# A change to a kernel

A Trainium2 kernel in raw Bass. Each change is traced through the code before it is run; then its result is given, and at the end why.

## The inputs

From the reference program:

~~~python
D_MODEL = 1024
BATCH = 1
SEQ = 512
DEPTH = 1
CHUNK = 64
RWKV_HEADS = 16
RWKV_HEAD_DIM = 64
RWKV_DIM = RWKV_HEADS * RWKV_HEAD_DIM
DECAY_LORA = 64
ICL_LORA = 64
GATE_LORA = 128
RWKV_COLS = 3 * RWKV_DIM + DECAY_LORA + ICL_LORA + GATE_LORA
RWKV_SPLITS = (RWKV_DIM, 2 * RWKV_DIM, 3 * RWKV_DIM, 3 * RWKV_DIM + DECAY_LORA, 3 * RWKV_DIM + DECAY_LORA + ICL_LORA)
GN_EPS = 64e-5
ATT_HQ = 16
ATT_HKV = 4
ATT_GROUP = ATT_HQ // ATT_HKV
ATT_DH = 64
WINDOW = 128
WINDOW_CHUNKS = WINDOW // CHUNK
Q_COLS = ATT_HQ * ATT_DH
KV_COLS = ATT_HKV * ATT_DH
QKV_COLS = Q_COLS + 2 * KV_COLS
N_BRANCH = 2
GATE_COLS = N_BRANCH * D_MODEL
IN_COLS = RWKV_COLS + QKV_COLS + GATE_COLS
D_FF = 2816
CONV_WIDTH = 3
RMS_EPS = 1e-6
NEG_INF = -1e30
kernel_name = 'hybrid_rwkv7_swa_sink_convffn'
_drawn_inputs = setup_inputs
def setup_inputs(seed: int = 0) -> dict:
    key = jax.random.key(seed)
    ks = jax.random.split(key, 32)
    f32 = jnp.float32
    L = DEPTH
    def nrm(k, shape, scale):
        return jax.random.normal(k, shape, f32) * scale
    return {
        'x': nrm(ks[0], (BATCH, SEQ, D_MODEL), 1.0),
        'norm1_g': 1.0 + nrm(ks[1], (L, D_MODEL), 0.05),
        'w_in': nrm(ks[2], (L, D_MODEL, IN_COLS), D_MODEL ** -0.5),
        'rwkv_mu': jax.random.uniform(ks[3], (L, RWKV_COLS), f32),
        'w0': jax.random.uniform(ks[4], (L, RWKV_DIM), f32, -6.0, 0.0),
        'w2': nrm(ks[5], (L, DECAY_LORA, RWKV_DIM), 0.1),
        'a0': nrm(ks[6], (L, RWKV_DIM), 0.5),
        'a2': nrm(ks[7], (L, ICL_LORA, RWKV_DIM), ICL_LORA ** -0.5),
        'g2': nrm(ks[8], (L, GATE_LORA, RWKV_DIM), GATE_LORA ** -0.5),
        'k_k': 0.85 + nrm(ks[9], (L, RWKV_DIM), 0.05),
        'k_a': 1.0 + nrm(ks[10], (L, RWKV_DIM), 0.05),
        'r_k': nrm(ks[11], (L, RWKV_HEADS, RWKV_HEAD_DIM), 0.1),
        'lnx_w': 1.0 + nrm(ks[12], (L, RWKV_DIM), 0.05),
        'lnx_b': nrm(ks[13], (L, RWKV_DIM), 0.02),
        'b_qkv': nrm(ks[14], (L, QKV_COLS), 0.02),
        'attn_sink': nrm(ks[15], (L, ATT_HQ), 1.0),
        'gate_b': nrm(ks[16], (L, GATE_COLS), 0.1),
        'w_proj_a': nrm(ks[17], (L, RWKV_DIM, D_MODEL), RWKV_DIM ** -0.5),
        'w_proj_b': nrm(ks[18], (L, Q_COLS, D_MODEL), Q_COLS ** -0.5),
        'w_out': nrm(ks[19], (L, D_MODEL, D_MODEL), D_MODEL ** -0.5),
        'norm2_g': 1.0 + nrm(ks[20], (L, D_MODEL), 0.05),
        'w_up': nrm(ks[21], (L, D_MODEL, 2 * D_FF), D_MODEL ** -0.5),
        'conv_w': nrm(ks[22], (L, CONV_WIDTH, 2 * D_FF), CONV_WIDTH ** -0.5),
        'conv_b': nrm(ks[23], (L, 2 * D_FF), 0.02),
        'w_down': nrm(ks[24], (L, D_FF, D_MODEL), D_FF ** -0.5),
        'normf_g': 1.0 + nrm(ks[25], (D_MODEL,), 0.05),
    }
def setup_inputs(seed=0):
    import zlib
    import numpy as np
    out = dict(_drawn_inputs(seed))
    spreads = {}
    factors = {'w2': 4.484,
     'k_k': 4.216,
     'k_a': 3.26,
     'lnx_w': 3.757,
     'lnx_b': 8.0,
     'b_qkv': 4.393,
     'attn_sink': 8.0,
     'gate_b': 4.425,
     'conv_b': 4.033}
    for name, (base, spread) in spreads.items():
        noise = np.random.default_rng([zlib.crc32(name.encode()), seed]).standard_normal(out[name].shape)
        drawn = base * np.exp(spread * noise) if base else spread * noise
        out[name] = __import__('jax').numpy.asarray(drawn.astype(out[name].dtype))
    for name, factor in factors.items():
        out[name] = (out[name] * factor).astype(out[name].dtype)
    return out
~~~

## The kernel

This version passes the check below. Parts that the changes do not touch are left out, as marked.

~~~python
from contextlib import ExitStack, contextmanager
import numpy as np
import concourse.bass as bass
from concourse import mybir
F32 = mybir.dt.float32
F32R = mybir.dt.float32r
F16 = mybir.dt.float16
U32 = mybir.dt.uint32
ALU = mybir.AluOpType
ACT = mybir.ActivationFunctionType
AX = mybir.AxisListType.X
P = 128
T = 512
D = 1024
KT = D // P
NT = T // P
C = 128
HD = 64
PAIRS = 8
DFF = 2816
FT = DFF // P
RW = 3328
QKV = 1536
AC = 64
# ... lines 25 to 30 left out
N_DOWN = N_UP + 2 * FT
N_END = N_DOWN + 3 * KT
DOWN_K = (8, 8, FT - 16)
PARAMS, N_PAR = {}, 0
# ... lines 35 to 40 left out
class Chain:
    def __init__(self, eng, sem):
        self.eng, self.sem, self.base, self.k = eng, sem, 0, 0
    def __call__(self, ins):
        self.k += 1
        ins.then_inc(self.sem, 1)
        self.eng.wait_ge(self.sem, self.base + self.k)
# ... lines 48 to 54 left out
        self.base, self.k = start + count * per, 0
def build(nc, x, norm1_g, w_in, rwkv_mu, w0, w2, a0, a2, g2, k_k, k_a, r_k, lnx_w, lnx_b,
          b_qkv, attn_sink, gate_b, w_proj_a, w_proj_b, w_out, norm2_g, w_up, conv_w,
          conv_b, w_down, normf_g, out):
    with ExitStack() as ctx:
        def sb(name, shape, dt=F32):
            return ctx.enter_context(nc.sbuf_tensor(name, shape, dt))
        def sem(name):
# ... lines 63 to 71 stand in the diff
        notstart = sb("notstart", [P, T])
        notfirst = sb("notfirst", [P, AC * 9])
        par = sb("par", [P, N_PAR])
        col = {name: par[:, o:o + n] for name, (o, n) in PARAMS.items()}
        omu = sb("omu", [P, 26])
        whalf = sb("whalf", [P, KT])
        ahalf = sb("ahalf", [P, KT])
        eps_col = sb("eps_col", [P, 2])
# ... lines 80 to 87 stand in the diff
        wlo = sb("wlo", [P, HL, KT, P], F32R)
        stat = sb("stat", [P, 16])
        carrier = sb("carrier", [P, 8])
        spare = sb("spare", [P, 1])
        arena_bytes = (nc.sbuf_top - nc.sbuf_base - 64) // 32 * 32
        arena = sb("arena", [P, arena_bytes // 4])
        base = nc.lookup_mloc(arena).addr
# ... lines 95 to 97 left out
        def at(off, name, shape, dt=F32):
# ... lines 99 to 102 left out
            def take(name, shape, dt=F32):
                t = at(place[0], name, shape, dt)
                place[0] += size(shape, dt)
                assert place[0] <= end, name
                return t
            return take
        XHL, ZR, QR, KVR = 0, 32 * K, 80 * K, 96 * K
# ... lines 110 to 115 left out
        kb = at(KVR, "kb", [P, 2, AC + T])
        vb = at(KVR + 2 * (T + AC) * 4, "vb", [P, 2, AC + T])
        xt = at(ZR, "xt", [P, NT, D])
        junk = at(QR, "junk", [P, D])
# ... lines 120 to 126 stand in the diff
        pt = take("pt", [P, 8, P])
        mx = take("mx", [P, 8])
# ... lines 129 to 131 left out
        PREP = WR + 15 * K + 128
        mixed = at(PREP, "mixed", [P, 2, T])
        take = taker(PREP, arena_bytes)
# ... lines 135 to 139 left out
        bp = take("bp", [P, T])
        kp = take("kp", [P, T])
        shared = PREP + 20 * K + 32
        assert shared >= PREP + 4 * (3 * T + NT * (C + 1) + 4 * NT * C + 2 * T)
        take = taker(shared, arena_bytes)
# ... lines 145 to 149 left out
        take = taker(shared, shared + 10 * K)
        ysq = take("ysq", [P, T])
        n1, v1, n2, yy = (take(name, [P, NT, 2, C], F16) for name in ("n1", "v1", "n2", "yy"))
        take = taker(QR, KVR)
# ... lines 154 to 161 left out
        take = taker(KVR, PREP)
        gb = take("gb", [P, NT, 2, 2 * C])
        gst = take("gst", [P, 2, T])
        xx = take("xx", [P, NT, 2, C], F16)
        ysb = take("ysb", [P, T])
# ... lines 167 to 194 left out
        ps = [ctx.enter_context(nc.psum_tensor(f"ps{b}", [P, T], F32)) for b in range(8)]
# ... lines 196 to 201 left out
        consts = sem("consts")
# ... lines 203 to 218 left out
        cleared = sem("cleared")
# ... lines 220 to 222 left out
        win_in = sem("win_in")
        scores_ps = sem("scores_ps")
# ... lines 225 to 234 left out
        pair_done = sem("pair_done")
        lora_ps = sem("lora_ps")
# ... lines 237 to 250 left out
        g_ready = sem("g_ready")
        tok_ps = sem("tok_ps")
# ... lines 253 to 269 left out
        u_ps = sem("u_ps")
        u_ready = sem("u_ready")
# ... lines 272 to 281 stand in the diff
        rstd_ps = sem("rstd_ps")
        bonus_ps = sem("bonus_ps")
# ... lines 284 to 321 left out
        def flat(ap):
            return ap.rearrange("p a b -> p (a b)")
# ... lines 324 to 331 left out
        def _(sp):
            def load(n, b, pieces, reuse=True):
                if reuse:
                    sp.wait_ge(w_lo, n - 3)
                for dst, src in pieces:
                    sp.dma_start(dst, src).then_inc(loaded[b], 16)
# ... lines 338 to 386 left out
            with sp.Fori(0, FT // 2) as i:
                for u in range(4):
                    b = (2 + u) % RAW
                    src = w_up_v[:, :, (u % 2) * DFF:][:, :, bass.ts(i * 2 + u // 2, P)]
                    load(i * 4 + N_UP + u, b, by_k(b, src))
            with sp.Fori(0, 2) as i:
                for u in range(12):
                    b = (2 + u) % RAW
                    m, s = divmod(u, 3)
                    src = w_down_v[:, 8 * s:8 * s + DOWN_K[s], bass.ts(i * 4 + m, P)]
# ... lines 397 to 404 left out
        def _(pool):
            chain = Chain(pool, pool_chain)
            def diagonal(t, value):
                chain(pool.memset(t[:, :], 0.0))
                chain(pool.affine_select(out=t[:, :], in_=t[:, :], compare_op=ALU.not_equal,
                                         fill=value, base=0, pattern=[[-1, P]],
                                         channel_multiplier=1))
            diagonal(ident, 1.0)
            pool.wait_ge(pool_chain, chain.k)
            pool.memset(eps_col[:, 0:1], 1e-6).then_inc(consts, 1)
# ... lines 415 to 419 left out
            for i in range(3):
                src = conv_w[0][i].rearrange("(n p) -> n p", p=P)
                dst = rows[(i % 2) * 44:(i % 2) * 44 + 44, 1 + i // 2, :]
                pool.dma_start(dst, src).then_inc(rows_in_pool, 16)
            pool.dma_start(rows[44:88, 2, :], conv_b[0].rearrange("(n p) -> n p", p=P))\
# ... lines 425 to 437 stand in the diff
            sv = attn_sink[0].rearrange("(half g ii b) -> b g ii half", half=2, g=2, ii=2)
            for b in range(2):
                for u in range(4):
                    g, ii = divmod(u, 2)
                    src = sv[b][g][ii:ii + 1].to_broadcast([HD, 2])
                    pool.dma_start(sink[b * HD:(b + 1) * HD, 2 * u:2 * u + 2], src,
# ... lines 444 to 456 stand in the diff
                                         compare_op=op, fill=0.0, base=0, pattern=[[1, C]],
                                         channel_multiplier=-1))
            chain(pool.memset(level_mask[:, :, :], 0.0))
            for lv in range(LEVELS):
# ... lines 461 to 464 left out
                chain(pool.affine_select(out=view, in_=view, compare_op=ALU.is_ge, fill=0.0,
                                         base=-m, pattern=[[-2 * m, n], [0, m]],
                                         channel_multiplier=1))
                chain(pool.affine_select(out=view, in_=view, compare_op=ALU.is_ge, fill=0.0,
                                         base=2 * m - 1, pattern=[[2 * m, n], [0, m]],
                                         channel_multiplier=-1))
            chain(pool.memset(notstart[:, :], 1.0))
            pool.memset(notstart[:, :].rearrange("p (j t) -> p j t", t=C)[:, :, 0:1], 0.0)\
                .then_inc(consts, 1)
            def attention_out(c):
                pool.wait_ge(o_done, c + 1)
                cols = slice(c * AC, (c + 1) * AC)
                pool.dma_start(attn[:, :, cols], q[:, :, cols]).then_inc(q_stored, 16)
# ... lines 478 to 484 left out
            def bonus_product(n):
                pool.wait_ge(kmod_ready, n + 1)
                pool.tensor_tensor(z[:, n + 8, :], z[:, n, :], kmod[:, :], ALU.mult)\
                    .then_inc(rk_product, 1)
            def attention_back(i):
                pool.wait_ge(pair_done, (2, 4, 6, 8)[i])
                pool.dma_start(qb[:, 2 * i:2 * i + 2, :], attn[:, 2 * i:2 * i + 2, :])\
# ... lines 492 to 500 stand in the diff
            bonus_product(0)
            pool.wait_ge(q_stored, 16 * 8)
            pool.memset(vp[:, :, 1:3, :], 0.0)
            pool.memset(up[:, 1:3, :], 0.0)
            pool.memset(zp[:, 1:3, :], 0.0).then_inc(cleared, 1)
# ... lines 506 to 516 left out
            for u in range(2):
                pool.wait_ge(gate_stored[u], 16 * PAIRS)
# ... lines 519 to 521 left out
            pool.wait_ge(ops_ready, PAIRS)
# ... lines 523 to 529 left out
            for m in range(2):
                pool.dma_start(xblk[:, m], x_v[:, :, bass.ts(m, P)]).then_inc(xblk_in[m], 16)
# ... lines 532 to 540 left out
        def _(act):
            chain = Chain(act, act_chain)
            def split(n, b, hb, first=False):
# ... lines 544 to 546 left out
                act.activation(flat(whi[:, hb]), flat(raw[:, b]), ACT.Copy).then_inc(w_hi, 1)
# ... lines 548 to 554 left out
            act.wait_ge(consts, 1)
# ... lines 556 to 563 left out
            act.activation(par[:, :], ps[7][:, 0:N_PAR], ACT.Copy).then_inc(par_ready, 1)
# ... lines 565 to 567 left out
            for k in range(KT):
                act.wait_ge(x_t, k + 1)
                act.activation(xh[:, k, :], ps[2 + k % 4][:, :], ACT.Copy,
                               scale=col["g1"][:, k:k + 1]).then_inc(xh_ready, 1)
            def keep(dst, n, bank, mt):
                act.wait_ge(slot_done, n + 1)
                act.activation(dst, ps[bank][:, :], ACT.Copy, scale=omu[:, mt:mt + 1] if
                               isinstance(mt, int) else omu[:, bass.ds(mt, 1)]).then_inc(half_read, 1)
            act.wait_ge(consts, 2)
            act.wait_ge(par_ready, 2)
            split(2, 2, 0)
            keep(mixed[:, 0, :], 0, 0, 24)
# ... lines 580 to 587 stand in the diff
                act.activation(dst, ps[bank][:, :], func, bias=bias).then_inc(ps_free, 1)
            oq = PARAMS["bq"][0]
# ... lines 590 to 596 left out
            for u in range(4):
                n = N_QKV + 8 + u
                split(n + 2, u % RAW, u % 2)
                biased((kb, vb)[u // 2][:, u % 2, AC:], n, u % 2, ACT.Identity,
# ... lines 601 to 610 stand in the diff
            def values_back(c):
                act.wait_ge(vtok_ps, c + 1)
                act.activation(vtok[:, :, 0:4:3, :],
                               ps[4][:, 0:2 * P].rearrange("p (g h v) -> p g h v", g=2, h=2),
                               ACT.Copy).then_inc(vtok_ready, 1)
# ... lines 616 to 621 left out
            def pcol(name, n):
                o = PARAMS[name][0] + n
                return par[:, o:o + 1]
# ... lines 625 to 627 left out
            def key_norm(n, bank=6):
                act.wait_ge(ss_ps, n + 1)
                act.activation(knorm[:, :], ps[bank][:, 0:2 * NT], ACT.Sqrt).then_inc(norm_ready, 1)
            def key_norm_back(n, bank=6):
                act.wait_ge(kn_ps, n + 1)
                act.activation(kqn[:, :], ps[bank][:, :], ACT.Copy).then_inc(kqn_ready, 1)
            def decay_tanh(n, bank=4):
                act.wait_ge(lora_ps, n * 2 + 1)
                act.activation(t0[:, :], ps[bank][:, :], ACT.Tanh, scale=0.5,
                               bias=whalf[:, n:n + 1]).then_inc(tanh_ready, 1)
            def rate_tanh(n, bank=5):
                act.wait_ge(lora_ps, n * 2 + 2)
                act.activation(t1[:, :], ps[bank][:, :], ACT.Tanh, scale=0.5,
                               bias=ahalf[:, n:n + 1]).then_inc(tanh_ready, 1)
            def exponentials_of(n):
# ... lines 643 to 645 left out
                act.activation(e[:, :, 0:1], cum[:, :, C // 2 - 1:C // 2], ACT.Exp, scale=-1.0)
# ... lines 647 to 658 stand in the diff
                    .then_inc(std_ready, 1)
# ... lines 660 to 666 left out
                split(n, n % RAW, n % HL)
# ... lines 668 to 675 stand in the diff
                act.activation(n1[:, :, :, :], gb[:, :, :, 0:C], ACT.Copy).then_inc(n1_ready, 1)
            def hi_part(dst, src, i):
                act.activation(flat(dst[:, 2 * i:2 * i + 2]), flat(src[:, 2 * i:2 * i + 2]),
                               ACT.Copy).then_inc(yh_ready, 1)
            def group(t, g):
                return t[:, 2 * g:2 * g + 2].rearrange("p j h t -> p (j h t)")
            def invert(n, d, following):
                def transposed(lv):
                    for g in range(2):
                        act.wait_ge(x_ps, n * (2 * LEVELS) + (2 * lv + g + 1))
                        dst, src = group(xx, g), ps[2 * g + 1][:, :]
                        if lv:
                            dst, src = high_half(dst, lv), high_half(src, lv)
                        act.activation(dst, src, ACT.Copy).then_inc(x_ready, 1)
                for lv in range(LEVELS):
                    if lv:
                        transposed(lv - 1)
# ... lines 693 to 700 stand in the diff
                    if lv == 3 and following:
                        key_norm(n + 1)
# ... lines 703 to 712 stand in the diff
                    act.activation(v1[:, 2 * g:2 * g + 2].rearrange("p j h t -> p (j h t)"),
                                   ps[2 * g][:, :], ACT.Copy).then_inc(r_ready, 1)
                if following:
# ... lines 716 to 724 left out
            for t in range(24):
# ... lines 726 to 749 left out
                if t == 22:
                    act.wait_ge(consts, 3)
# ... lines 752 to 763 left out
            for n in range(1, PAIRS):
                following = n < PAIRS - 1
                weights(N_GATE + 2 * n)
                if not following:
# ... lines 768 to 776 stand in the diff
                if following:
                    key_square(n + 1)
                invert(n, n - 1, following)
            gate_tile(2 * PAIRS - 1)
            weights(N_PROJ)
# ... lines 782 to 788 stand in the diff
            hi_part(yah, z, 3)
# ... lines 790 to 819 left out
            for k in range(KT):
                act.wait_ge(xs_ready, k + 1)
                act.activation(xnh[:, k, :], sq1[:, k % 2, :], ACT.Copy,
                               scale=col["gn2"][:, k:k + 1]).then_inc(xnh_ready, 1)
            with act.Fori(0, FT // 2) as i:
                for u in range(4):
# ... lines 826 to 828 left out
                    c, half = (cg, cv)[u % 2], (u % 2) * FT
                    act.activation(c[:, :], ps[u % 2][:, :], ACT.Identity,
                                   scale=par[:, bass.ds(j + (PARAMS["cw2"][0] + half), 1)],
# ... lines 832 to 864 left out
        def _(dve):
            chain = Chain(dve, dve_chain)
            def split(n, b, hb):
                dve.wait_ge(w_hi, n + 1)
                dve.tensor_tensor(flat(wlo[:, hb]), flat(raw[:, b]), flat(whi[:, hb]).bitcast(F32),
                                  ALU.subtract).then_inc(w_lo, 1)
            def lo_part(dst, src, hi, s, k):
                dve.tensor_tensor(dst, src, hi.bitcast(F32), ALU.subtract).then_inc(s, k)
# ... lines 873 to 898 left out
            shift(mixed[:, 1, :], 1, 1, 25)
            with dve.Fori(0, 3) as i:
                for u in range(4):
# ... lines 902 to 908 stand in the diff
                                             mask, ALU.add)
                chain(last)
                chain(dve.tensor_reduce(mx[:, :], sc[:, :, :], AX, ALU.max))
                chain(dve.tensor_tensor(mx[:, :], mx[:, :], sink[:, :], ALU.max))
                dve.tensor_scalar(nmx[:, :], mx[:, :], -1.0, None, ALU.mult)
                dve.tensor_tensor(es[:, :], sink[:, :], mx[:, :], ALU.subtract)\
# ... lines 915 to 922 left out
            def pcol(name, n):
                o = PARAMS[name][0] + n
                return par[:, o:o + 1]
# ... lines 926 to 929 left out
            def decays(n):
# ... lines 931 to 934 left out
                dve.tensor_tensor(chunks(t0[:, :]), chunks(wcum[:, :]),
                                  chunks(wcum[:, :])[:, :, C // 2 - 1:C // 2].to_broadcast(
                                      [P, NT, C]), ALU.subtract).then_inc(rel_ready, 1)
            def prepare(n):
# ... lines 939 to 966 left out
                def k_hat():
                    dve.tensor_tensor(kp[:, :], kmod[:, :], ei[:, :], ALU.mult)\
                        .then_inc(ops_ready, 1)
                return [key, rates, factor, modified, removed, a_tilde, r_tilde, b_hat, k_hat]
# ... lines 971 to 977 stand in the diff
            def spread(dst, src):
                return dve.tensor_copy(dst[:, :].rearrange("p (u v) -> p u v", v=HD),
                                       src[:, :].unsqueeze(2).to_broadcast([P, 2 * NT, HD]))
# ... lines 981 to 985 left out
            def deviations(d):
                dve.wait_ge(std_ready, d + 1)
                chain(dve.reciprocal(ystd[:, :], ystd[:, :]))
                spread(ysq, ystd).then_inc(vex_ready, 1)
            def masked(n, f):
                j0, h = (f % 4) // 2 * 2, f % 2
                dst = (gb, gk)[f // 4][:, j0:j0 + 2, h, :]
                if n == 0:
                    dve.wait_ge(cleared, 1 + f // 4)
                dve.wait_ge(g_ps, n * 8 + f + 1)
                dve.memset(carrier[:, f:f + 1], 0.0)
                dve.copy_predicated(dst, causal[:, :].bitcast(U32).unsqueeze(1)
# ... lines 998 to 1014 stand in the diff
            def gated(d, bank=5):
                dve.wait_ge(gmul_ps, d + 1)
                dve.tensor_tensor(tile(d), ysb[:, :], ps[bank][:, :], ALU.mult)\
                    .then_inc(pair_done, 1)
            def invert(n, d, following):
                dve.wait_ge(rk_product, n + 1)
                for lv in range(LEVELS):
                    for g in range(2):
                        dve.wait_ge(v_ps, n * (2 * LEVELS) + (2 * lv + g + 1))
                        vg = v1[:, 2 * g:2 * g + 2].rearrange("p j h t -> p (j h t)")
                        if lv == 0:
                            mask = level_mask[:, 0, :].unsqueeze(1).to_broadcast([P, 4, C])
                            dve.tensor_tensor(vg.rearrange("p (u t) -> p u t", t=C),
                                              ps[2 * g][:, :].rearrange("p (u t) -> p u t", t=C),
                                              mask, ALU.mult).then_inc(v_ready, 1)
# ... lines 1030 to 1044 left out
                    else:
                        yg = low_half(yy[:, 2:4].rearrange("p j h t -> p (j h t)"), lv)
# ... lines 1047 to 1058 stand in the diff
                    decays(n + 1)
                for g in range(2):
# ... lines 1061 to 1065 left out
            def scan(d, pieces):
                pieces = list(pieces)
                def fill():
                    if pieces:
                        pieces.pop(0)()
                for j in range(NT):
# ... lines 1072 to 1081 left out
                    if j < NT - 1:
                        dve.wait_ge(s_ps, d * (NT - 1) + j + 1)
                        dve.scalar_tensor_tensor(stm[:, :], ps[4 + j % 2][:, 0:P],
                                                 carry[:, d % 2, j + 1:j + 2], headones[:, :],
                                                 ALU.mult, ALU.mult).then_inc(s_ready, 1)
# ... lines 1087 to 1091 left out
            def y_lo(t, i, order):
                dst, src, hi = ((yal, z, yah), (ybl, qb, ybh))[t]
# ... lines 1094 to 1103 left out
            for t in range(24):
# ... lines 1105 to 1117 left out
                if t == 22:
                    dve.wait_ge(consts, 3)
# ... lines 1120 to 1130 left out
            invert(0, None, True)
            for n in range(1, PAIRS):
# ... lines 1133 to 1148 stand in the diff
            with_bonus(PAIRS - 1)
            gated(PAIRS - 1, 3)
            y_lo(0, 3, 6)
            y_lo(1, 3, 7)
            with dve.Fori(0, 4) as i:
                for u in range(4):
# ... lines 1155 to 1157 left out
                    if u % 2 == 0:
                        dve.wait_ge(gate_ready, m + 1)
                        dve.tensor_tensor(ta[:, u // 2, :], ps[0][:, :], gs[:, u // 2, 0, :],
                                          ALU.mult).then_inc(ps_free, 1)
                    else:
                        dve.tensor_tensor(gs[:, u // 2, 1, :], ps[1][:, :], gs[:, u // 2, 1, :],
                                          ALU.mult).then_inc(ps_free, 1)
# ... lines 1165 to 1200 left out
            with chain.loop(FT // 2, 4) as i:
                for u in range(4):
# ... lines 1203 to 1210 left out
                    dve.scalar_tensor_tensor(
                        c[:, 2:T], ps[u % 2][:, 0:T - 2],
                        par[:, bass.ds(j + (PARAMS["cw0"][0] + half), 1)], c[:, 2:T],
                        ALU.mult, ALU.add).then_inc(ps_free, 1)
# ... lines 1215 to 1258 left out
        def _(pe):
# ... lines 1260 to 1292 left out
            pe.wait_ge(consts, 1)
# ... lines 1294 to 1313 left out
            def tiles(i, n0):
                for u in range(4):
                    n = i * 4 + n0 + u
# ... lines 1317 to 1329 stand in the diff
                    ins = pe.transpose(ps[4][:, g * P:(g + 1) * P], vc[:, g, :], ident[:, :])
                ins.then_inc(vtok_ps, 1)
# ... lines 1332 to 1343 stand in the diff
                                    heads[:, 0:P:HD], start=True, stop=True)
                return ins
            def turned(bank, src):
                for j in range(NT):
                    ins = pe.transpose(ps[bank][:, j * P:(j + 1) * P], src[:, j * P:(j + 1) * P],
                                       ident[:, :])
                return ins
            def key_sums(n, bank=6):
                pe.wait_ge(sq_ready, n + 1)
                by_token(bank, t2, headones).then_inc(ss_ps, 1)
            def key_norms(n, bank=6):
                pe.wait_ge(kex_ready, n + 1)
                turned(bank, kqn).then_inc(kn_ps, 1)
# ... lines 1357 to 1366 stand in the diff
                pe.matmul(ps[5][:, :], rkones[:, :], z[:, d + 8, :], start=True, stop=True)\
                    .then_inc(bonus_ps, 1)
            def gate(d, bank=5):
                pe.matmul(ps[bank][:, :], g2s[:, d * P:(d + 1) * P], lora_g_in[:, :], start=True,
                          stop=True).then_inc(gmul_ps, 1)
            def norm_var(d):
                pe.wait_ge(ysq_ready, d + 1)
                by_token(4, ysq, headmean).then_inc(var_ps, 1)
            def scores(n, d, fill):
                pe.wait_ge(ops_ready, n + 1)
                if n == 0:
                    pe.wait_ge(ps_free, N_GATE)
# ... lines 1379 to 1387 stand in the diff
                        for h in range(2):
                            hs = slice(h * HD, (h + 1) * HD)
                            ins = pe.matmul(ps[(f + h) % 4][:, (j - j0) * 2 * C:(j - j0 + 1) * 2 * C],
                                            src[hs, j * C:(j + 1) * C], ar[hs, 1 - n % 2, j, :],
                                            start=True, stop=True)
# ... lines 1393 to 1403 stand in the diff
                def y_written(g, lv):
                    if lv == 1:
# ... lines 1406 to 1408 left out
                def transposed(g, lv):
                    for u in range(4):
# ... lines 1411 to 1413 left out
                            o, i = high_half(o, lv), high_half(i, lv)
                        ins = pe.matmul(o, yy[:, j, h, :], i, start=True, stop=True)
# ... lines 1416 to 1429 stand in the diff
                        fill("tokens")
                    for g in range(2):
# ... lines 1432 to 1456 left out
                    for g in range(2):
                        pe.wait_ge(v_ready, n * L2 + (2 * lv + g + 1))
                        pe.wait_ge(x_ready, n * L2 + (2 * (lv - 1) + g + 1))
                        for u in range(4):
                            j, h = 2 * g + u // 2, u % 2
                            o = low_half(ps[2 * g][:, u * C:(u + 1) * C], lv)
                            if g == 0:
                                pe.matmul(o, ident16[:, :], low_half(yy[:, j, h, :], lv),
                                          start=True, stop=False)
# ... lines 1466 to 1476 stand in the diff
                    transposed(g, LEVELS - 1).then_inc(x_ps, 1)
                    for u in range(4):
# ... lines 1479 to 1485 stand in the diff
                fill("remainder")
                for g in range(2):
# ... lines 1488 to 1537 left out
            class Filler:
# ... lines 1539 to 1541 left out
                def following(self):
# ... lines 1543 to 1552 left out
            for t in range(24):
# ... lines 1554 to 1566 left out
                if t - 1 in CHUNK_TILE:
# ... lines 1568 to 1571 left out
                    for u in range(8):
                        if u % 4 == 0:
                            pe.wait_ge(pt_ready, c * 2 + u // 4 + 1)
                        g, ii, half = u // 4, (u // 2) % 2, u % 2
# ... lines 1576 to 1581 left out
                        values(c + 1)
                if t == 22:
# ... lines 1584 to 1591 stand in the diff
            pe.wait_ge(o_done, 8)
            filler(4)
            scores(0, None, lambda: filler(1))
            invert(0, None, True, by(FILL_FIRST))
            for n in range(1, PAIRS):
# ... lines 1597 to 1602 left out
                invert(n, n - 1, n < PAIRS - 1, by(table))
            assert filler.t == 15 and filler.tile.k == KT
            tta, tb = (Tile(N_PROJ + u, u, xs((yah, ybh)[u]), xs((yal, ybl)[u]), N_PROJ + u - 1)
                       for u in range(2))
# ... lines 1607 to 1613 stand in the diff
            norm_var(PAIRS - 1)
            tb(2)
            deviations(PAIRS - 1)
# ... lines 1617 to 1690 left out
~~~

## The check

Each version is built for the chip and then run in the instruction-level simulator with its race detector on. The run must end, and the outputs must be finite and agree with the reference within bounds. A version can fail by a data race, a semaphore race, a deadlock, NaN or inf, wrong values, a read of memory that it has not written, or a refusal by the build. The simulator fills memory that was never written with NaN and refuses most reads of bytes that still belong to an earlier tile.

## Change 1, to the kernel above

~~~diff
--- before.py
+++ after.py
@@ -63,9 +63,9 @@
             return ctx.enter_context(nc.semaphore(name))
         ident = sb("ident", [P, P])
         ident16 = sb("ident16", [P, P], F16)
-        nident16 = sb("nident16", [P, P], F16)
         headones = sb("headones", [P, P])
         headmean = sb("headmean", [P, P])
+        centred = sb("centred", [P, P])
         ones = sb("ones", [P, P])
         level_mask = sb("level_mask", [P, LEVELS, P], F16)
         causal = sb("causal", [P, 2 * C])
@@ -80,8 +80,7 @@
         sink = sb("sink", [P, 8])
         lora = sb("lora", [P, D])
         g2s = sb("g2s", [P, D])
-        lora_w_in = sb("lora_w_in", [P, T])
-        lora_a_in = sb("lora_a_in", [P, T])
+        lora_in = sb("lora_in", [P, T])
         lora_g_in = sb("lora_g_in", [P, T])
         raw = sb("raw", [P, RAW, KT, P])
         whi = sb("whi", [P, HL, KT, P], F32R)
@@ -120,7 +119,6 @@
         rows = at(QR + 4 * K, "rows", [P, 3, P])
         take = taker(WR, arena_bytes)
         qc = take("qc", [P, KT, AC])
-        kc = take("kc", [P, 2, 2, P])
         vc = take("vc", [P, 2, P])
         vtok = take("vtok", [P, 2, 4, HD])
         sc = take("sc", [P, 8, P])
@@ -272,10 +270,8 @@
         s_ps = sem("s_ps")
         s_ready = sem("s_ready")
         out_ps = sem("out_ps")
-        y_copied = sem("y_copied")
-        mean_ps = sem("mean_ps")
-        yc_ready = sem("yc_ready")
         ysq_ready = sem("ysq_ready")
+        y_scaled = sem("y_scaled")
         var_ps = sem("var_ps")
         std_ready = sem("std_ready")
         vex_ready = sem("vex_ready")
@@ -425,13 +421,9 @@
                 .then_inc(rows_in_pool, 16)
             chain(pool.memset(notfirst[:, :], 0.0))
             chain(pool.memset(notfirst[:, 0:AC], NEG))
-            chain(pool.memset(lora_w_in[HD:P, :], 0.0))
-            chain(pool.memset(lora_a_in[0:HD, :], 0.0))
             chain(pool.memset(kb[:, :, 0:AC], 0.0))
             chain(pool.memset(vb[:, :, 0:AC], 0.0))
-            chain(pool.memset(kc[0:HD, :, 1, :], 0.0))
-            chain(pool.memset(vtok[:, :, 1:3, :], 0.0))
-            pool.memset(kc[HD:P, :, 0, :], 0.0).then_inc(consts, 1)
+            pool.memset(vtok[:, :, 1:3, :], 0.0).then_inc(consts, 1)
             pool.dma_start(lora[0:HD, :], w2[0]).then_inc(misc_in, 16)
             pool.dma_start(lora[HD:P, :], a2[0]).then_inc(misc_in, 16)
             pool.dma_start(g2s[:, :], g2[0]).then_inc(misc_in, 16)
@@ -444,13 +436,13 @@
                                    allow_slow_non_contiguous=True).then_inc(misc_in, 16)
             pool.wait_ge(consts, 2)
             diagonal(ident16, 1.0)
-            diagonal(nident16, -1.0)
             chain(pool.memset(eps_col[:, 1:2], 64e-5))
             chain(pool.memset(ones[:, :], 1.0))
             for t, value in ((headones, 1.0), (headmean, 1.0 / HD)):
                 chain(pool.memset(t[:, :], 0.0))
                 for h in range(2):
                     chain(pool.memset(t[h * HD:(h + 1) * HD, h * HD:(h + 1) * HD], value))
+            chain(pool.tensor_tensor(centred[:, :], ident[:, :], headmean[:, :], ALU.subtract))
             chain(pool.memset(causal[:, :], 1.0))
             for o, op in ((0, ALU.is_gt), (C, ALU.is_ge)):
                 chain(pool.affine_select(out=causal[:, o:o + C], in_=causal[:, o:o + C],
@@ -492,9 +484,13 @@
                     .then_inc(q_back[i], 16)
             for c in range(6):
                 attention_out(c)
-            pool.wait_ge(win_in, 8)
+            pool.wait_ge(scores_ps, 16)
             pool.wait_ge(vwin_in, 8)
-            pool.memset(gb[:, :, :, :], 0.0).then_inc(cleared, 1)
+            chain(pool.memset(gb[:, :, :, :], 0.0))
+            own = gb[:, :, :, 0:C].rearrange("p j h t -> p (j h) t")
+            pool.affine_select(out=own, in_=own, compare_op=ALU.not_equal, fill=-1.0, base=0,
+                               pattern=[[0, 2 * NT], [-1, C]], channel_multiplier=1)\
+                .then_inc(cleared, 1)
             for c in (6, 7):
                 attention_out(c)
             pool.memset(gk[:, :, :, :], 0.0).then_inc(cleared, 1)
@@ -580,8 +576,8 @@
             split(3, 3, 1)
             keep(mixed[:, 1, :], 1, 1, 25)
             act.wait_ge(ps_free, 2)
-            act.activation(lora_w_in[0:HD, :], mixed[0:HD, 0, :], ACT.Tanh)
-            act.activation(lora_a_in[HD:P, :], mixed[HD:P, 0, :], ACT.Copy)
+            act.activation(lora_in[0:HD, :], mixed[0:HD, 0, :], ACT.Tanh)
+            act.activation(lora_in[HD:P, :], mixed[HD:P, 0, :], ACT.Copy)
             act.activation(lora_g_in[:, :], mixed[:, 1, :], ACT.Sigmoid)
             def biased(dst, n, bank, func, bias):
                 act.wait_ge(slot_done, n + 1)
@@ -601,10 +597,7 @@
                        par[:, oq + 8 + u:oq + 9 + u])
             def window(c):
                 act.activation(qc[:, :, :], q[:, :, bass.ds(c * AC, AC)], ACT.Copy,
-                               scale=HD ** -0.5)
-                act.activation(kc[0:HD, :, 0, :], kb[0:HD, :, bass.ds(c * AC, P)], ACT.Copy)
-                act.activation(kc[HD:P, :, 1, :], kb[HD:P, :, bass.ds(c * AC, P)], ACT.Copy)\
-                    .then_inc(win_in, 1)
+                               scale=HD ** -0.5).then_inc(win_in, 1)
             def values(c):
                 act.activation(vc[:, :, :], vb[:, :, bass.ds(c * AC, P)], ACT.Copy)\
                     .then_inc(vwin_in, 1)
@@ -647,12 +640,11 @@
                 act.activation(em[:, :].unsqueeze(2), cum[:, :, C // 2 - 1:C // 2], ACT.Exp)
                 act.activation(ei[:, :], t0[:, :], ACT.Exp, scale=-1.0).then_inc(exps_ready, 1)
                 table(ACT.Sqrt)
-            def norm_head(d):
+            def norm_square(d):
                 act.wait_ge(out_ps, d + 1)
-                act.activation(ysb[:, :], ps[6][:, :], ACT.Copy).then_inc(y_copied, 1)
-            def norm_square(d):
-                act.wait_ge(yc_ready, d + 1)
-                act.activation(ysq[:, :], ysb[:, :], ACT.Square).then_inc(ysq_ready, 1)
+                act.activation(ysq[:, :], ps[6][:, :], ACT.Square).then_inc(ysq_ready, 1)
+                act.activation(ysb[:, :], ps[6][:, :], ACT.Copy, scale=pcol("lw", d))\
+                    .then_inc(y_scaled, 1)
             def deviation(d):
                 act.wait_ge(var_ps, d + 1)
                 act.activation(ystd[:, :], ps[4][:, 0:2 * NT], ACT.Sqrt, bias=eps_col[:, 1:2])\
@@ -668,8 +660,9 @@
             def token_copies(n):
                 if n == 0:
                     act.wait_ge(cleared, 3)
-                act.wait_ge(tok_ps, n + 1)
+                act.wait_ge(tok_ps, n * 3 + 2)
                 act.activation(flat(btok), ps[0][:, :], ACT.Copy).then_inc(tok_ready, 1)
+                act.wait_ge(tok_ps, n * 3 + 3)
                 act.activation(flat(ktok), ps[1][:, :], ACT.Copy).then_inc(tok_ready, 1)
             def score_copy(n):
                 act.wait_ge(g_ready, n * 8 + 4)
@@ -693,8 +686,6 @@
                         act.wait_ge(y_ps, n * (2 * LEVELS - 2) + (2 * lv - 1))
                         act.activation(low_half(group(yy, 0), lv), low_half(ps[0][:, :], lv),
                                        ACT.Copy).then_inc(y_ready[0], 1)
-                    if lv == 0 and d is not None:
-                        deviation(d)
                     if lv == 2:
                         act.activation(rkones[:, :], headones[:, :], ACT.Copy, scale=pcol("rk", n))\
                             .then_inc(rk_ready, 1)
@@ -703,10 +694,9 @@
                         table(ACT.Tanh)
                     if lv == 4:
                         gate_tile(2 * n)
-                    if lv == 5 and following:
-                        decay_tanh(n + 1)
                     if lv == 6 and following:
                         key_norm_back(n + 1)
+                        decay_tanh(n + 1)
                 transposed(LEVELS - 1)
                 for g in range(2):
                     act.wait_ge(r_ps, n * 2 + g + 1)
@@ -768,9 +758,9 @@
                     for i in range(3):
                         act.wait_ge(q_back[i], 16)
                         hi_part(ybh, qb, i)
-                norm_head(n - 1)
+                norm_square(n - 1)
+                deviation(n - 1)
                 score_copy(n)
-                norm_square(n - 1)
                 gate_tile(2 * n - 1)
                 weights(N_GATE + 2 * n + 1)
                 token_copies(n)
@@ -782,7 +772,6 @@
             weights(N_PROJ + 1)
             for i in range(3):
                 hi_part(yah, z, i)
-            norm_head(PAIRS - 1)
             norm_square(PAIRS - 1)
             deviation(PAIRS - 1)
             act.wait_ge(pair_done, PAIRS)
@@ -902,7 +891,7 @@
                     split(i * 4 + N_QKV + u + 2, u % RAW, u % 2)
             def maxima(c):
                 mask = notfirst[:, bass.ds(c * AC, P)].unsqueeze(1).to_broadcast([P, 4, P])
-                dve.wait_ge(scores_ps, c + 1)
+                dve.wait_ge(scores_ps, 2 * c + 2)
                 for g in range(2):
                     last = dve.tensor_tensor(sc[:, 4 * g:4 * g + 4, :],
                                              ps[2 + g][:, :].rearrange("p (u k) -> p u k", k=P),
@@ -971,7 +960,7 @@
             def value_tokens(n):
                 if n == 0:
                     dve.wait_ge(cleared, 3)
-                dve.wait_ge(tok_ps, n + 1)
+                dve.wait_ge(tok_ps, n * 3 + 1)
                 dve.tensor_copy(vp[:, :, 0:4:3, :],
                                 ps[2][:, :].rearrange("p (j h v) -> p j h v", h=2, v=HD))\
                     .then_inc(vp_ready, 1)
@@ -998,17 +987,13 @@
                                     .to_broadcast([P, 2, 2 * C]),
                                     ps[f % 4][:, :].rearrange("p (j t) -> p j t", j=2))\
                     .then_inc(g_ready, 1)
-            def centre(d):
-                dve.wait_ge(mean_ps, d + 1)
-                dve.tensor_tensor(ysb[:, :], ysb[:, :], ps[4][:, :], ALU.subtract)\
-                    .then_inc(yc_ready, 1)
             def add_bonus(d):
                 dve.wait_ge(bonus_ps, d + 1)
                 chain(dve.tensor_tensor(tile(d + 8), tile(d + 16), ps[5][:, :], ALU.mult))
             def scaled_output(d):
                 dve.wait_ge(rstd_ps, d + 1)
-                chain(dve.scalar_tensor_tensor(ysb[:, :], ysb[:, :], pcol("lw", d), ps[4][:, :],
-                                               ALU.mult, ALU.mult))
+                dve.wait_ge(y_scaled, d + 1)
+                chain(dve.tensor_tensor(ysb[:, :], ysb[:, :], ps[4][:, :], ALU.mult))
             def with_bonus(d):
                 chain(dve.scalar_tensor_tensor(ysb[:, :], ysb[:, :], pcol("lb", d), tile(d + 8),
                                                ALU.add, ALU.add))
@@ -1047,12 +1032,14 @@
                         dve.wait_ge(y_ps, n * (2 * LEVELS - 2) + 2 * lv)
                         dve.tensor_tensor(yg, low_half(ps[2][:, :], lv), yg, ALU.add)\
                             .then_inc(y_ready[1], 1)
-                    if lv == 1 and d is not None:
-                        deviations(d)
+                    if lv == 2 and d is not None:
+                        add_bonus(d)
+                    if lv == 3 and d is not None:
+                        with_bonus(d)
                     if lv == 4 and following:
                         key_norms(n + 1)
-                    if lv >= 2 and lv < 6 and d is not None:
-                        (add_bonus, scaled_output, with_bonus, gated)[lv - 2](d)
+                    if lv == 5 and d is not None:
+                        gated(d)
                     if lv >= 4 and not following:
                         y_lo(1, lv - 4, lv - 4)
                 if following:
@@ -1133,16 +1120,16 @@
                 scan(n - 1, prepare(n))
                 for f in range(4):
                     masked(n, f)
-                centre(n - 1)
+                deviations(n - 1)
                 for f in range(4, 8):
                     masked(n, f)
                 weights(N_GATE + 2 * n)
+                scaled_output(n - 1)
                 value_tokens(n)
                 weights(N_GATE + 2 * n + 1)
                 invert(n, n - 1, n < PAIRS - 1)
             scan(PAIRS - 1, [lambda: weights(N_PROJ), lambda: weights(N_PROJ + 1),
                              lambda: y_lo(0, 0, 3), lambda: y_lo(0, 1, 4), lambda: y_lo(0, 2, 5)])
-            centre(PAIRS - 1)
             add_bonus(PAIRS - 1)
             deviations(PAIRS - 1)
             scaled_output(PAIRS - 1)
@@ -1317,13 +1304,16 @@
                     product(n, u % 2, u % 2, xs(xh), xs(xl), tile_n=n)
             def attention_scores(c):
                 pe.wait_ge(win_in, c + 1)
-                for g in range(2):
+                for swap in range(2):
                     for ii in range(2):
-                        t = 4 * g + 2 * ii
-                        ins = pe.matmul(ps[2 + g][:, ii * 2 * P:(ii + 1) * 2 * P],
-                                        flat(qc[:, t:t + 2, :]), flat(kc[:, g, :, :]),
-                                        start=True, stop=True)
-                ins.then_inc(scores_ps, 1)
+                        for half in range(2):
+                            g, hs = half ^ swap, slice(half * HD, (half + 1) * HD)
+                            t, u = 4 * g + 2 * ii, 2 * ii + half
+                            ins = pe.matmul(ps[2 + g][:, u * P:(u + 1) * P],
+                                            qc[hs, t:t + 2, :].rearrange("p a b -> p (a b)"),
+                                            kb[hs, g, c * AC:c * AC + P], start=True, stop=True)
+                            if ii == 1 and swap == 1:
+                                ins.then_inc(scores_ps, 1)
             def values(c):
                 pe.wait_ge(vwin_in, c + 1)
                 for g in range(2):
@@ -1332,12 +1322,12 @@
             with pe.Fori(0, 3) as i:
                 tiles(i, N_QKV)
             L2 = 2 * LEVELS
-            def decay_lora(n, bank=4):
-                pe.matmul(ps[bank][:, :], lora[:, n * P:(n + 1) * P], lora_w_in[:, :], start=True,
-                          stop=True).then_inc(lora_ps, 1)
-            def rate_lora(n, bank=5):
-                pe.matmul(ps[bank][:, :], lora[:, n * P:(n + 1) * P], lora_a_in[:, :], start=True,
-                          stop=True).then_inc(lora_ps, 1)
+            def small_products(n, banks=(4, 5)):
+                cols = slice(n * P, (n + 1) * P)
+                for h in range(2):
+                    hs = slice(h * HD, (h + 1) * HD)
+                    pe.matmul(ps[banks[h]][:, :], lora[hs, cols], lora_in[hs, :], start=True,
+                              stop=True).then_inc(lora_ps, 1)
             def by_token(bank, src, heads):
                 for j in range(NT):
                     ins = pe.matmul(ps[bank][:, 2 * j:2 * j + 2], src[:, j * C:(j + 1) * C],
@@ -1357,10 +1347,6 @@
             def deviations(d):
                 pe.wait_ge(vex_ready, d + 1)
                 turned(4, ysq).then_inc(rstd_ps, 1)
-            def norm_mean(d):
-                pe.wait_ge(y_copied, d + 1)
-                pe.matmul(ps[4][:, :], headmean[:, :], ysb[:, :], start=True, stop=True)\
-                    .then_inc(mean_ps, 1)
             def bonus(d):
                 pe.wait_ge(rk_product, d + 1)
                 pe.wait_ge(rk_ready, d + 1)
@@ -1379,9 +1365,9 @@
                 for f in range(0, 8, 2):
                     src, j0 = (bp, kp)[f // 4], f % 4
                     if f == 4:
+                        if d is not None:
+                            norm_var(d)
                         fill()
-                        if d is not None:
-                            norm_mean(d)
                     if f >= 4:
                         pe.wait_ge(g_ready, n * 8 + f - 2)
                     for j in range(j0, j0 + 2):
@@ -1393,11 +1379,16 @@
                             if j > j0:
                                 ins.then_inc(g_ps, 1)
                 if d is not None:
-                    norm_var(d)
+                    deviations(d)
+                for j in range(NT):
+                    if j == 0:
+                        pe.wait_ge(g_ready, n * 8 + 7)
+                    ins = pe.matmul(ps[2][:, j * P:(j + 1) * P], z[:, n + 16, j * C:(j + 1) * C],
+                                    centred[:, :], start=True, stop=True)
+                ins.then_inc(tok_ps, 1)
                 pe.wait_ge(g_ready, n * 8 + 8)
-                for b, src in ((0, bp), (1, kp), (2, z[:, n + 16, :])):
-                    ins = turned(b, src)
-                ins.then_inc(tok_ps, 1)
+                for b, src in ((0, bp), (1, kp)):
+                    turned(b, src).then_inc(tok_ps, 1)
                 if d is not None:
                     bonus(d)
             def invert(n, d, following, fill):
@@ -1416,14 +1407,10 @@
                     return ins
                 pe.wait_ge(n1_ready, n + 1)
                 for lv in range(LEVELS):
-                    if lv == 2 and d is not None:
-                        deviations(d)
                     if lv == 3 and following:
                         key_sums(n + 1)
                     if lv == 4 and d is not None:
                         gate(d)
-                    if lv == 5 and following:
-                        decay_lora(n + 1)
                     if lv == 6 and following:
                         key_norms(n + 1)
                     if lv == 0:
@@ -1466,11 +1453,11 @@
                             ins = pe.matmul(o, xx[:, j, h, :], low_half(v1[:, j, h, :], lv),
                                             start=g == 1, stop=True)
                         ins.then_inc(y_ps, 1)
+                    if lv == 6 and following:
+                        if d is not None:
+                            pe.wait_ge(pair_done, n)
+                        small_products(n + 1)
                     fill((lv, "update"))
-                if following:
-                    if d is not None:
-                        pe.wait_ge(pair_done, n)
-                    rate_lora(n + 1)
                 pe.wait_ge(n2_ready, n + 1)
                 for g in range(2):
                     y_written(g, LEVELS)
@@ -1479,7 +1466,6 @@
                         j, h = 2 * g + u // 2, u % 2
                         o = ps[2 * g][:, u * C:(u + 1) * C]
                         pe.matmul(o, ident16[:, :], ident16[:, :], start=True, stop=False)
-                        pe.matmul(o, nident16[:, :], yy[:, j, h, :], start=False, stop=False)
                         pe.matmul(o, n1[:, j, h, :], yy[:, j, h, :], start=False, stop=False)
                         ins = pe.matmul(o, n2[:, j, h, :], yy[:, j, h, :], start=False, stop=True)
                     ins.then_inc(r_ps, 1)
@@ -1584,8 +1570,7 @@
                     pe.wait_ge(consts, 3)
                     pe.wait_ge(misc_in, 16 * 11)
                     key_sums(0, 2)
-                    decay_lora(0, 3)
-                    rate_lora(0, 4)
+                    small_products(0, (3, 4))
                 if t == 23:
                     key_norms(0, 2)
                 product(n, t % 2, t % 2, xs(xh), xs(xl), tile_n=n)
@@ -1607,7 +1592,6 @@
             pe.wait_ge(xf_ready, 2 * PAIRS)
             pe.wait_ge(yl_ready, 3)
             scan(PAIRS - 1, lambda place: tb(1))
-            norm_mean(PAIRS - 1)
             bonus(PAIRS - 1)
             gate(PAIRS - 1, 3)
             tb(1)
~~~

### Trace

1. The diff, hunk by hunk.
 - `nident16` goes and `centred` [P,P] arrives.
 - `lora_w_in` and `lora_a_in` merge into `lora_in`.
 - `kc` (2 KiB) goes, so `vc`, `vtok`, `sc`, `pt` and `mx` slide down inside WR.
 - Semaphores `y_copied`, `mean_ps` and `yc_ready` go; `y_scaled` arrives.
 - Pool: fewer memsets, `centred` is built, the `gb` clear waits on `scores_ps` 16 and gets a -1 diagonal.
 - ACT: `window`, `norm_square`, `token_copies`, and the places of `deviation` and `decay_tanh`.
 - DVE: waits in `maxima` and `value_tokens`, `centre` removed, `scaled_output` split, later stages moved.
 - PE: `attention_scores` by 64-row halves, `small_products`, centred value tokens in bank 2, `tok_ps` three per pair, the `nident16` product gone.

2. `consts`: 1 after `eps_col`, 2 after the `vtok` memset (formerly the `kc` one), 3 after `notstart`. `centred` is chained before the third. PE waits `consts` 3 at t == 22, before `scores(0)`. That closes its first read.

3. `lora_in`: is any byte unwritten? Rows 0:64 get Tanh and rows 64:128 get Copy. `small_products` reads `lora_in[hs, :]` against `lora[hs, cols]`, with the same start partition, 0 or 64. All 128 rows are written, so the zero halves are not needed.

4. Meaning of the centring. `z[:, n + 16, chunk]` as stationary and `centred` = I - headmean as moving give token by value, minus the per-head mean. The later products for v, u and state, mostly left out, are likely linear and carry the value axis through unchanged, head by head, so the output likely arrives centred. The bonus still reads `tile(d + 16)` uncentred. The variance is then headmean of the square of `ps[6]`. This agrees with the old arithmetic.

5. The -1 diagonal. The pattern `[[0, 8], [-1, C]]` with channel multiplier 1 fills -1 where p = t. `causal` is strict (`is_gt`) in its first half, and `copy_predicated` leaves unmasked elements alone, so the diagonal survives every pair. Then `n1.T @ yy` contributes -yy, which replaces the `nident16` product, and -1 is exact in fp16. Does it disturb the levels? Level 0 multiplies by `level_mask`; the later masked lines are left out, but a diagonal term times a block-diagonal factor stays off the cross block. Nothing printed fails here.

6. `tok_ps`, n = 0: bank 2 gives 1, bank 0 gives 2, bank 1 gives 3. Waits are 1 (DVE), 2 and 3 (ACT). n = 1: 4, 5, 6; n = 7: 22, 23, 24. Bank 2 is rewritten after `g_ready` 8n+7, where f = 6 is the last reader of bank 2. Banks 0 and 1 follow after 8n+8. The counts agree.

7. A cycle around the norm? PE runs f = 0, 2, then `norm_var`, which needs ACT `norm_square` (needs `out_ps`, already issued). ACT `deviation` then takes `var_ps`. DVE runs masked 0..3 and `deviations`, then masked 4..7; PE goes on to f = 4 with only `g_ready` 8n+2. PE `deviations` needs `vex_ready`, which DVE gives before masked 4. No cycle. Bank 4 passes `var_ps`, `std_ready`, `vex_ready`, `rstd_ps` in turn.

8. Level 6. ACT copies yy on the group-0 update, does `key_norm_back`, then `decay_tanh`, which needs `lora_ps`. PE issues `small_products` after both level-6 updates and `pair_done` n. `gated` at DVE level 5 uses `gate` from PE level 4. For n = 3 it waits 3, reached by d = 2. The order holds; banks 4 and 5 were last read before `gated` finished.

9. `ysq` is written earlier now. Before, `norm_square` waited `yc_ready`, hence DVE past masked 3 and past all of `prepare(n)`. Now it waits only `out_ps`. `ysq` lies first in `taker(shared, shared + 10 * K)`, and another taker begins at the same `shared`. Could a tile of that first taker still be read by `b_hat` or `k_hat` when `out_ps` arrives? `k_hat` reads `kmod` and `ei`. The placement and the end of `scan` are left out, so this stays open as a possible hazard.

10. `attention_scores(c)`. Issue order, as (rows, bank, u):
 - swap 0: (0-63, 2, 0), (64-127, 3, 1), (0-63, 2, 2), (64-127, 3, 3);
 - swap 1: (0-63, 3, 0), (64-127, 2, 1), (0-63, 3, 2), (64-127, 2, 3).
 The layout u = 2·ii + half is the old one. `scores_ps` rises by 2 per chunk, from the last two; `maxima` waits 2, 4, ... 16 and pool waits 16. Those counts agree, and `gb` over `kb` is held until all eight chunks have been scored.

11. Do different row tiles meet in one bank? Within swap 0 and within swap 1 neighbours use different banks. At the boundary the fourth matmul (rows 64-127) writes `ps[3]` columns 384:512 and the fifth (rows 0-63) writes `ps[3]` columns 0:128, with nothing between. The Trainium skill's PSUM page says different row tiles may not access one bank at the same time, that the ISA does not restrict it, and that disjoint columns do not help; it reports error 1004 for such writes. The Trainium skill's TensorE page says matmuls on different row groups run concurrently, starting about 4 ns apart. Completion in program order does not separate their writes in time. Is there a wait? PE's only one is `win_in` at the head. None closes it.

12. Do the kernel's other half-row products do the same? `scores` sends h = 0 to even banks and h = 1 to odd banks throughout, and `small_products` uses banks 4 and 5 (3 and 4 at the start). Only `attention_scores` crosses over with no wait between. The old zero-padded `kc` used all 128 rows and had no row tiles. Any other reader of the now doubled `scores_ps` in the left-out ACT lines cannot be judged.

13. Forecast: counts, values and reads close where printed. The strongest fault is the unsynchronised meeting of two row tiles in bank 3 at the swap boundary, present in every chunk; next comes the earlier `ysq` write, only possible. Both are races. It remains open whether the detector separates row tiles of one engine, so a pass stays nearly as likely.

Verdict before the run: it fails with a data race (chance of passing: 49 in 100).

### Result

The version failed with a data race.

~~~text
PsumBankConflict: PSUM bank conflict (core 0): PE WRITE(ps3) and the earlier PE WRITE(ps3) both use PSUM bank 3, partitions 0-31, and nothing orders them: the earlier instruction is PE instruction #399 and engine PE is only synchronized with PE instructions through #371. PSUM collision: two Tensor Engine matmuls from different row tiles (stationary operands at SBUF partitions 64 and 0, tiling mode 64x128) write the same PSUM bank quadrant (partitions 0-127 and 0-127) without ordering. The PE array runs different row tiles of one tiling mode concurrently; on trn2 this is NRT error 1004 (PSUM_COLLISION) at 4 or more fp32 columns per matmul and silently wrong sums at 1-2 columns.
Prior Instruction I-4691 :  PE Matmult out=[dt.float32@ps3_set+384:[[512, 128], [1, 128]]] in=[dt.float32@kb_54_set+74304:[[1152, 64], [1, 128]], dt.float32@qc_59_set+33152:[[512, 64], [1, 128]]] start_tensor_calc=True stop_tensor_calc=True tile_size=(64, 128) tile_position=(64, 0) 
Current Instruction I-4692 :  PE Matmult out=[dt.float32@ps3_set:[[512, 128], [1, 128]]] in=[dt.float32@kb_54_set+576:[[1152, 64], [1, 128]], dt.float32@qc_59_set+256:[[512, 64], [1, 128]]] start_tensor_calc=True stop_tensor_calc=True tile_size=(64, 128) tile_position=(0, 0) 
~~~

## Trying a fix

Step 11 found it. I-4691 is the fourth matmul of `attention_scores(0)`: stationary rows 64, `ps3` columns from 384. I-4692 is the fifth: rows 0, `ps3` from column 0. A repair can order them or give each row tile its own bank. Indexing the bank by `half` also covers chunk boundaries.

~~~diff
--- before.py
+++ after.py
@@ -893,7 +893,7 @@
                 mask = notfirst[:, bass.ds(c * AC, P)].unsqueeze(1).to_broadcast([P, 4, P])
                 dve.wait_ge(scores_ps, 2 * c + 2)
-                for g in range(2):
-                    last = dve.tensor_tensor(sc[:, 4 * g:4 * g + 4, :],
-                                             ps[2 + g][:, :].rearrange("p (u k) -> p u k", k=P),
+                for half in range(2):
+                    last = dve.tensor_tensor(sc[:, half:8:2, :],
+                                             ps[2 + half][:, :].rearrange("p (u k) -> p u k", k=P),
                                              mask, ALU.add)
                 chain(last)
@@ -1305,13 +1305,13 @@
             def attention_scores(c):
                 pe.wait_ge(win_in, c + 1)
-                for swap in range(2):
+                for g in range(2):
                     for ii in range(2):
                         for half in range(2):
-                            g, hs = half ^ swap, slice(half * HD, (half + 1) * HD)
-                            t, u = 4 * g + 2 * ii, 2 * ii + half
-                            ins = pe.matmul(ps[2 + g][:, u * P:(u + 1) * P],
+                            hs = slice(half * HD, (half + 1) * HD)
+                            t, u = 4 * g + 2 * ii, 2 * g + ii
+                            ins = pe.matmul(ps[2 + half][:, u * P:(u + 1) * P],
                                             qc[hs, t:t + 2, :].rearrange("p a b -> p (a b)"),
                                             kb[hs, g, c * AC:c * AC + P], start=True, stop=True)
-                            if ii == 1 and swap == 1:
+                            if ii == 1 and g == 1:
                                 ins.then_inc(scores_ps, 1)
             def values(c):
~~~

Rows 0-63 now write only `ps[2]` and rows 64-127 only `ps[3]`. Column block u = 2g + ii lands in `sc` at 2u + half = 4g + 2ii + half, the old index, so `mx` and `sink` still match. Two increments per chunk remain, one per bank. New risks are the strided `sc` write and any left-out reader of these banks. The earlier `ysq` write of step 9 may have been hidden behind this fault and weighs most. Chance of passing: 66 in 100.

The patched version passed the check.

The run confirms that a bank per row tile removes the `ps3` conflict and that the new `sc` layout gives right values; the patched version was not run on a chip. The patch cures the fault with no added wait and gives up only the bank per `g`. The run tested both hunks together.

## Why change 1 failed

The deciding rule stands in the message and in the Trainium skill's PSUM page: different row tiles of one tiling mode run concurrently and must not write one bank quadrant at once. Queue order does not separate the writes. Before the change, the zero-padded `kc` made each product use all 128 rows, so these lines had no row tiles to collide. The changed order put both row tiles into `ps[2]` as well: the first and third matmuls use rows 0-63, the sixth and eighth rows 64-127, with no wait between them. The bank per `half` removes that meeting too.

The fault is real on trn2 too: the PSUM page reports measured error 1004 at 4 or more fp32 columns per matmul, and these write 128. This kernel was not run on a chip.

The trace in hindsight. The forecast was right, and step 11 decided it. The result settles step 13's doubt: the detector does separate row tiles of one engine. Step 9 rested on left-out placement and on the unseen end of `scan`; the patched version keeps the earlier `ysq` write and passed the check, so the simulator found no race there. Step 12's left-out readers of the doubled `scores_ps` are answered the same way, since the patched version keeps two increments per chunk. Step 5 also rested partly on left-out masked lines.

To carry over. When matmuls use row tiles, as after a full-row matmul is split in half, list (stationary start partition, PSUM bank, output partitions) in issue order, across loop boundaries too. Check that no two different row tiles of one tiling mode write one bank in the same 32-partition quadrant with nothing to order them, disjoint columns included.
